# A change to a kernel

A Trainium2 kernel in raw Bass. Each change is traced through the code before it is run; then its result is given, and at the end why.

## The inputs

From the reference program:

~~~python
D_MODEL = 1024
BATCH = 1
SEQ = 256
DEPTH = 2
DA_HEADS = 4
DA_HEAD_DIM = 64
DA_QK_WIDTH = DA_HEADS * 2 * DA_HEAD_DIM
DA_V_WIDTH = DA_HEADS * 2 * DA_HEAD_DIM
MLA_HEADS = 8
MLA_Q_LORA = 384
MLA_KV_LORA = 256
MLA_NOPE = 64
MLA_ROPE = 32
MLA_V = 64
ROPE_THETA = 10000.0
SC_WIDTH = 512
SC_KERNEL = 3
CF_WIDTH = 512
CF_KERNEL = 31
N_BRANCHES = 4
FFN_DIM = 2816
FFN_KERNEL = 3
N_MOD = 6
Q_BLOCK = 128
NORM_EPS = 1e-6
LN_EPS = 1e-5
IN_SIZES = (DA_QK_WIDTH, DA_QK_WIDTH, DA_V_WIDTH,
            MLA_Q_LORA, MLA_KV_LORA, MLA_ROPE,
            SC_WIDTH, SC_WIDTH, SC_WIDTH,
            2 * CF_WIDTH,
            N_BRANCHES * D_MODEL)
IN_WIDTH = (3 * DA_QK_WIDTH + MLA_Q_LORA + MLA_KV_LORA + MLA_ROPE
            + 3 * SC_WIDTH + 2 * CF_WIDTH + N_BRANCHES * D_MODEL)
DEPTH_2 = 4
N_MIXERS = 3
PLE_DIM = 256
D_FF = 2816
EPS = 1e-6
HG_HEADS = 8
HG_DK = D_MODEL // HG_HEADS
HG_DV = D_MODEL // HG_HEADS
HG_CHUNK = 64
ML_HEADS = 4
ML_CHUNK = 64
SW_HEADS = 16
def setup_inputs(seed=0):
    out = dict(first_inputs(seed))
    for name, value in second_inputs(seed + 1).items():
        if name != "x":
            out[name + "_2"] = value
    return out
def setup_inputs(seed=0):
    import zlib
    import numpy as np
    out = dict(_drawn_inputs(seed))
    spreads = {}
    factors = {'g_pre_mix': 3.205,
     'da_lam_q1': 4.409,
     'da_lam_k1': 3.784,
     'da_lam_q2': 6.914,
     'da_lam_k2': 4.092,
     'da_g_subln': 8.0,
     'mla_g_cq': 8.0,
     'mla_g_ckv': 8.0,
     'cf_conv_b': 8.0,
     'cf_ln_g': 8.0,
     'cf_ln_b': 42.404,
     'g_post_mix': 4.383,
     'g_pre_ffn': 3.864,
     'g_post_ffn': 5.083,
     'hg_lower_bounds_2': 3.101,
     'hg_g_norm_2': 4.939,
     'ml_norm_2': 8.0,
     'sw_q_norm_2': 8.0,
     'sw_k_norm_2': 22.756,
     'sw_sinks_2': 23.376}
    for name, (base, spread) in spreads.items():
        noise = np.random.default_rng([zlib.crc32(name.encode()), seed]).standard_normal(out[name].shape)
        drawn = base * np.exp(spread * noise) if base else spread * noise
        out[name] = __import__('jax').numpy.asarray(drawn.astype(out[name].dtype))
    for name, factor in factors.items():
        out[name] = (out[name] * factor).astype(out[name].dtype)
    return out
~~~

## The kernel

This version passes the check below. Parts that the changes do not touch are left out, as marked.

~~~python
import math
from contextlib import ExitStack
import numpy as np
import concourse.bass as bass
from concourse import mybir
F32 = mybir.dt.float32
F32R = mybir.dt.float32r
U32 = mybir.dt.uint32
I32 = mybir.dt.int32
ALU = mybir.AluOpType
ACT = mybir.ActivationFunctionType
AX = mybir.AxisListType.X
D = 1024
T = 256
NC = 8
NF = 22
TILE = 1024
NEG = -1e30
# ... lines 19 to 25 stand in the diff
                    ("hg_lb", 32), ("hg_g_norm", 2), ("ml_b_if", 2), ("ml_norm", 8),
                    ("sw_q_norm", 1), ("sw_k_norm", 1), ("sw_sinks", 16), ("w_if", 64), ("spare", 10)]:
        PARAM_COLS[name] = at
        at += n
    return at
NPAR = _plan_params()
# ... lines 32 to 39 stand in the diff
NCON = _plan_consts()
def constants():
    c = np.zeros((128, NCON), np.float32)
# ... lines 43 to 48 left out
    put("islope", np.tile(inverse[None, :], (128, 1)))
# ... lines 50 to 59 left out
    lev = []
# ... lines 61 to 64 left out
    rot = np.zeros((128, 96), np.float32)
# ... lines 66 to 69 left out
    inv = np.zeros((128, 1), np.float32)
# ... lines 71 to 75 left out
    put("rst", np.tile((np.arange(256) % 64 != 0).astype(np.float32), (128, 1)))
# ... lines 77 to 97 left out
WIN = plan_win()
CF0, DA0, SCU0, SCB0, MLA0, GATE0 = 0, 4, 10, 14, 16, 18
# ... lines 100 to 121 left out
        self.sems, self.count, self.at, self.real = sems, {}, {}, False
    def done(self, name, *key, by=1):
        signal = SEMAPHORE.get(name, name)
        self.count[signal] = self.count.get(signal, 0) + by
# ... lines 126 to 131 left out
    def when(self, name, *key):
        signal = SEMAPHORE.get(name, name)
        return self.sems(signal), self.at[(name, *key)] if self.real else 1
    def step(self, name):
        self.count[name] = self.count.get(name, 0) + 1
# ... lines 137 to 142 left out
    def use(self, bank, *step):
        before, self.freed[bank] = self.freed[bank], step
        return before
class Counting:
    def matmul(self, *a, **k):
        return self
    def transpose(self, *a, **k):
        return self
    def activation(self, *a, **k):
        return self
    def tensor_tensor(self, *a, **k):
        return self
    def tensor_scalar(self, *a, **k):
        return self
    def scalar_tensor_tensor(self, *a, **k):
        return self
# ... lines 159 to 170 left out
    def dma_start(self, *a, **k):
        return self
    def preload_act_table_set(self, *a, **k):
        return self
    def then_inc(self, *a):
        return self
    def wait_ge(self, *a):
        return self
class Pair:
    def __init__(self, hi, lo):
        self.hi, self.lo = hi, lo
    def __getitem__(self, at):
        return Pair(self.hi[at], self.lo[at])
class Operand:
    def __init__(self, both):
        self.both, self.hi, self.lo = both, both[:, 0, :], both[:, 1, :]
# ... lines 187 to 189 left out
    def chunk(self, k):
        return self[:, k * T:(k + 1) * T]
# ... lines 192 to 197 left out
def xk(t, k):
    return t[:, k * T:(k + 1) * T]
class Program:
    def __init__(self, nc, ctx, args, order):
        self.nc, self.args, self.order = nc, args, order
# ... lines 203 to 207 left out
        def sb(name, n, dt=F32):
            return ctx.enter_context(nc.sbuf_tensor(name, [128, n], dt))
        self.m = Marks(sem)
        self.NL, self.NH = 11, 6
        with ExitStack() as inner:
            self.land = inner.enter_context(nc.sbuf_tensor("land", [128, self.NL * TILE], F32))
        self.wlo = sb("wlo", self.NL * TILE, F32R)
# ... lines 215 to 218 left out
        with ExitStack() as inner:
            self.ra1 = inner.enter_context(nc.sbuf_tensor("ra1", [128, 6656], F32R))
            self.fa1 = inner.enter_context(nc.sbuf_tensor("fa1", [128, 11392], F32))
# ... lines 222 to 226 left out
        self.par = sb("par", NPAR)
        self.con = sb("con", NCON)
        self.attn = sb("attn", 1152)
        self.trig = sb("trig", 512)
        self.mod = sb("mod", 96)
        self.tmps = sb("tmps", 10 * 512)
        self.small = sb("small", 704)
        self.sc = sb("sc", 16)
        self.causal = sb("causal", 256, F32R)
        self.bank = ctx.enter_context(nc.psum_tensor("ps", [128, 8 * 512], F32))
        self.ps = [self.bank[:, i * 512:(i + 1) * 512] for i in range(8)]
        self.part, self.ring = {}, {}
# ... lines 239 to 245 stand in the diff
        self.rewind()
    def rewind(self):
        self.banks = Banks()
        self.cursor = {"act": 0, "dve": 0, "pe": 0}
        self.ahead = {"act": 0, "dve": 0}
        self.mods = [n for n, (name, i, kind) in enumerate(self.order) if kind == "mod"]
    def P(self, name, j, rows=128):
        a = PARAM_COLS[name] + j
        return self.par[0:rows, a:a + 1]
    def C(self, name, a, n, p0=0, p1=128):
        a += CONST_COLS[name]
        return self.con[p0:p1, a:a + n]
    def t(self, i, n=512, p0=0, p1=128):
        return self.tmps[p0:p1, i * 512:i * 512 + n]
    def slot(self, n):
        name, i, _ = self.order[n]
        a = self.ring[n] % self.NL * TILE
        return self.land[:, a:a + self.args[name][i].shape[1]]
    def weights(self, n):
        name, i, _ = self.order[n]
        w = self.args[name][i].shape[1]
        a, b = self.part[n] % self.NH * TILE, self.ring[n] % self.NL * TILE
        return Pair(self.whi[:, a:a + w], self.wlo[:, b:b + w])
    def kind(self, engine):
        at = self.cursor[engine]
        return self.order[at][2] if at < len(self.order) else "end"
    def skip(self, engine):
        while self.kind(engine) not in ("split", "end"):
            self.cursor[engine] += 1
    def next(self, engine, name, i):
        n = self.cursor[engine]
        assert self.order[n][:2] == (name, i), (engine, self.order[n], name, i)
        self.cursor[engine] = n + 1
# ... lines 279 to 288 stand in the diff
            sp.dma_start(g.t(4)[64:96, 0:T].bitcast(I32), g.args["positions"].broadcast_to([32, T])).then_inc(
                *D_("positions", by=16))
        elif kind == "pT":
            sp.wait_ge(*W("x", f"hb{i}", 3))
            sp.dma_start(per_layer(g), g.args["pT"][i]).then_inc(*D_("pT", f"pl{i}", by=16))
        elif n in g.ring:
            r = g.ring[n]
# ... lines 296 to 302 stand in the diff
    for p in range(4):
        sp.wait_ge(*W("x", "end", p))
        sp.dma_start(g.args["out"][:, quarter(p)], g.x[:, quarter(p)]).then_inc(*D_("stored", p, by=16))
    sp.wait_ge(*W("stored", 3))
def landed(g, n):
    return g.m.when(f"landed{g.ring[n] % g.NL}", n)
def split_scalar(g, act, upto):
    D_, W = g.m.done, g.m.when
    while g.ahead["act"] < min(upto, len(g.split)):
        i = g.ahead["act"]
        n = g.split[i]
        if i >= g.NH:
            act.wait_ge(*W("tile", g.split[i - g.NH]))
        act.wait_ge(*landed(g, n))
        w = g.weights(n)
        act.activation(w.hi, g.slot(n), ACT.Copy).then_inc(*D_("w_hi", n))
        g.ahead["act"] = i + 1
def split_vector(g, dve, upto):
    D_, W = g.m.done, g.m.when
    while g.ahead["dve"] < min(upto, len(g.split)):
        i = g.ahead["dve"]
        n = g.split[i]
        g.ahead["dve"] = i + 1
        w = g.weights(n)
        dve.wait_ge(*W("w_hi", n))
        dve.tensor_tensor(w.lo, g.slot(n), w.hi.bitcast(F32), ALU.subtract).then_inc(*D_("w_lo", n))
        modulation_vector(g, dve, n)
# ... lines 330 to 351 left out
def mm3(pe, out, w, x, first, last, skip=False):
    pe.matmul(out, w.hi, x.hi, start=first, stop=False, skip_group_check=skip)
    pe.matmul(out, w.hi, x.lo, start=False, stop=False, skip_group_check=skip)
    return pe.matmul(out, w.lo, x.hi, start=False, stop=last, skip_group_check=skip)
# ... lines 356 to 358 left out
        mm = mm3(pe, out, w[:, k * width + col:k * width + col + m], x.chunk(k), k == 0, k == kc - 1)
# ... lines 360 to 362 left out
def proj_tensor(g, pe, name, j, bank, freed, x, ready=None):
    D_, W = g.m.done, g.m.when
    a, b = halves(j)
    ps = g.ps[bank]
    n = take_tensor(g, pe, name, a)
    pe.wait_ge(*W(*g.banks.use(bank, *freed)))
    if ready:
        pe.wait_ge(*W(*ready[0]))
        n2 = take_tensor(g, pe, name, b)
        for k in range(8):
            if k:
                pe.wait_ge(*W(*ready[k]))
# ... lines 375 to 380 left out
        return n2
    group(g, pe, n, 8, 128, 0, ps[:, 0:T], x).then_inc(*D_("tile", n))
# ... lines 383 to 389 stand in the diff
        for i, half in enumerate(halves(j)):
            n = take_tensor(g, pe, name, half)
            if i == 0:
# ... lines 393 to 398 stand in the diff
            if k == 7:
                mm.then_inc(*D_("tile", n))
MISC = 7
def modulation_vector(g, dve, upto):
    D_, W = g.m.done, g.m.when
    while g.mods and g.mods[0] < upto:
        n = g.mods.pop(0)
# ... lines 406 to 416 stand in the diff
NORM_TABLE, GATE_TABLE = "natural_log_exp_and_others", "exp_and_others"
def rsqrt_scalar(g, act, key, y, v):
    D_, W = g.m.done, g.m.when
# ... lines 420 to 422 left out
    act.activation(y, y, ACT.Exp, scale=-0.5).then_inc(*D_("rough", *key))
def rough_scalar(g, act, key, sums, y):
    D_, W = g.m.done, g.m.when
    act.wait_ge(*W(*sums))
    act.activation(y, g.ps[MISC][:, 0:T], ACT.Ln, bias=g.C("eps", 0, 1), scale=1.0 / D).then_inc(*D_("var_ln", *key))
    act.wait_ge(*W("var_ln", *key))
    act.activation(y, y, ACT.Exp, scale=-0.5).then_inc(*D_("rough", *key))
def rsqrt_vector(g, dve, key, out, v, y, z):
    D_, W = g.m.done, g.m.when
    dve.wait_ge(*W("rough", *key))
    dve.tensor_tensor(z, y, y, ALU.mult).then_inc(*D_("newton", *key, 0))
    dve.wait_ge(*W("newton", *key, 0))
    dve.scalar_tensor_tensor(z, z, -0.5, v, ALU.mult, ALU.mult).then_inc(*D_("newton", *key, 1))
    dve.wait_ge(*W("newton", *key, 1))
    dve.scalar_tensor_tensor(out, z, 1.5, y, ALU.add, ALU.mult).then_inc(*D_("factor", *key))
def conv3_vector(g, dve, out, src, name, j, step, key):
    D_, W = g.m.done, g.m.when
    dve.tensor_scalar(out, src[:, 2:258], g.P(name, j + 2 * step), None, ALU.mult).then_inc(*D_("tap", *key, 2))
    dve.wait_ge(*W("tap", *key, 2))
    dve.scalar_tensor_tensor(out, src[:, 1:257], g.P(name, j + step), out, ALU.mult, ALU.add).then_inc(*D_("tap", *key, 1))
    dve.wait_ge(*W("tap", *key, 1))
    dve.scalar_tensor_tensor(out, src[:, 0:256], g.P(name, j), out, ALU.mult, ALU.add).then_inc(*D_("tap", *key, 0))
FIRST = ["m0", "f0", "m1", "f1"]
STAGES = FIRST + [f"{a}{n}" for n in range(4) for a in ("ha", "mx", "hb", "pl")] + ["end"]
AFTER = dict(zip(STAGES, STAGES[1:]))
BEFORE = dict(zip(STAGES[1:], STAGES))
def x_ready(st, p):
    return ("x_in",) if st == "m0" else ("x", st, p)
def quarter(p):
    return slice(p * 512, (p + 1) * 512)
# ... lines 453 to 464 stand in the diff
        act.wait_ge(*W("crow_rows", b))
        act.activation(g.crow[:, b * 512:(b + 1) * 512], g.ps[b][:, :], ACT.Copy).then_inc(*D_("crow", b))
# ... lines 467 to 481 stand in the diff
    pe.wait_ge(*W("consts"))
    for b in range(2):
        pe.wait_ge(*W(*g.banks.use(b, "crow", b)))
        for k in range(4):
            c = g.sc[:, 4 * b + k:4 * b + k + 1].broadcast_to([128, 128])
# ... lines 487 to 492 stand in the diff
    D_, W = g.m.done, g.m.when
    sq = squares_buffer(g, st)
    for p in range(4):
        act.wait_ge(*W(*x_ready(st, p)))
        act.activation(sq[:, quarter(p)], g.x[:, quarter(p)], ACT.Square).then_inc(*D_("square", st, p))
def squares_tensor(g, pe, st):
    D_, W = g.m.done, g.m.when
    sq, ps = squares_buffer(g, st), g.ps[MISC]
# ... lines 501 to 505 left out
    mm.then_inc(*D_("sumsq", st))
# ... lines 507 to 512 left out
def shift_column(g, lay, shift, k):
    return g.mod[:, lay * 48 + shift + k:lay * 48 + shift + k + 1]
def modulated_scalar(g, act, st, lay, shift):
# ... lines 516 to 528 stand in the diff
            *D_("h_hi", st, k))
def var_vector(g, dve, st):
    D_, W = g.m.done, g.m.when
    dve.wait_ge(*W("var_ln", st))
    dve.tensor_scalar(g.small[:, 0:T], g.ps[MISC][:, 0:T], 1.0 / D, 1e-6, ALU.mult, ALU.add).then_inc(*D_("var", st))
def modulated_vector(g, dve, st, gname, lay, shift, scale):
# ... lines 535 to 558 stand in the diff
        if k < 8:
            dve.scalar_tensor_tensor(xk(xr, k), xk(g.x, k), A[:, k:k + 1], r, ALU.mult, ALU.mult).then_inc(
                *D_("normed", st, k))
        if k:
            h = g.h.chunk(k - 1)
            dve.wait_ge(*W("h_hi", st, k - 1))
            dve.scalar_tensor_tensor(h.lo, xk(xr, k - 1), shift_column(g, lay, shift, k - 1), h.hi.bitcast(F32), ALU.add,
                                     ALU.subtract).then_inc(*D_("h", st, k - 1))
# ... lines 567 to 577 left out
def ysquare_scalar(g, act, st, p):
    D_, W = g.m.done, g.m.when
    act.wait_ge(*W(*acc_done(g, st, p)))
    act.activation(g.fa1[:, 2048:4096][:, quarter(p)], g.ps[p][:, :], ACT.Square).then_inc(*D_("ysquare", st, p))
def ygated_scalar(g, act, st, p):
    D_, W = g.m.done, g.m.when
# ... lines 584 to 589 left out
    D_, W = g.m.done, g.m.when
# ... lines 591 to 597 left out
    D_, W = g.m.done, g.m.when
    ps, sq = g.ps[MISC], g.fa1[:, 2048:4096]
# ... lines 600 to 606 left out
def normed_scalar(g, act, st):
    act.preload_act_table_set(NORM_TABLE)
    early = 0 if st[0] == "f" else 2
    for p in range(4):
        ysquare_scalar(g, act, st, p)
        if p == early:
            ygated_scalar(g, act, st, 0)
    ygated_scalar(g, act, st, 1)
    rough_scalar(g, act, ("y", st), ("ysum", st), g.t(8)[:, 0:T])
    ygated_scalar(g, act, st, 2)
    ygated_scalar(g, act, st, 3)
def gate_gain_vector(g, dve, st):
    D_, W = g.m.done, g.m.when
    lay, gname, gate = int(st[1]), *(("g_post_mix", 16) if st[0] == "m" else ("g_post_ffn", 40))
    a, gc = lay * 48 + gate, PARAM_COLS[gname] + lay * 8
    dve.wait_ge(*W("mod", lay * 6 + gate // 8))
    dve.tensor_tensor(g.small[:, 568:576], g.mod[:, a:a + 8], g.par[:, gc:gc + 8], ALU.mult).then_inc(*D_("gate_gain", st))
def normed_vector(g, dve, st):
    D_, W = g.m.done, g.m.when
    v, r = g.small[:, 0:T], g.small[:, T:2 * T]
    ysquare_vector(g, dve, st)
    dve.wait_ge(*W("var_ln", "y", st))
    dve.tensor_scalar(v, g.ps[MISC][:, 0:T], 1.0 / D, 1e-6, ALU.mult, ALU.add).then_inc(*D_("var", "y", st))
    rsqrt_vector(g, dve, ("y", st), r, v, g.t(8)[:, 0:T], g.t(8)[:, T:2 * T])
    dve.wait_ge(*W("factor", "y", st))
def added_vector(g, dve, st, p):
    D_, W = g.m.done, g.m.when
# ... lines 634 to 636 left out
def update_vector(g, dve, st, p):
    D_, W = g.m.done, g.m.when
    s, nx = g.x[:, quarter(p)], AFTER[st]
    if st in FIRST:
        t = g.t(p)
        dve.wait_ge(*W("y_gated", st, p))
        dve.tensor_tensor(v2(t), v2(t), bc2(g.small[:, T:2 * T]), ALU.mult).then_inc(*D_("y_scaled", st, p))
        if p:
            added_vector(g, dve, st, p - 1)
        if p == 3:
            added_vector(g, dve, st, 3)
    elif st[0] == "m":
        dve.wait_ge(*W(*out_ready(g, st, p)))
        dve.tensor_tensor(s, s, g.ps[OUT_BANKS[st][p]][:, :], ALU.add).then_inc(*D_("x", nx, p))
def chunks(name, st):
    return [(name, st, k) for k in range(8)]
# ... lines 653 to 655 left out
    D_, W = g.m.done, g.m.when
# ... lines 657 to 665 left out
        mm = mm3(pe, g.ps[b][:, (m % 2) * T:(m % 2 + 1) * T], g.weights(n[c])[:, a:a + 128], y.chunk(c),
                 p + c == 0 and m % 2 == 0, last and c == 1, skip=True)
# ... lines 668 to 671 left out
def ffn_tensor(g, pe, st, up, up0, down, dn0, R):
    lead = 2
# ... lines 674 to 686 left out
def first_ffn_scalar(g, act, st, lay):
    D_, W = g.m.done, g.m.when
# ... lines 689 to 691 left out
    def chunk(j):
        take_scalar(g, act, "w_up", *halves(lay * 22 + j))
        s, o = g.fa1[:, 5120 + (j % 2) * T:5376 + (j % 2) * T], g.t(j % 2)
        act.wait_ge(*W("tap", st, j, 0))
        act.activation(s, o[:, 0:T], ACT.Silu).then_inc(*D_("silu", st, j))
        p = j // 2
        act.wait_ge(*W("up_read", st, j))
        if p >= 3:
            act.wait_ge(*W("tile", downs[p - 3]))
        act.activation(R[p % 3].chunk(j % 2).hi, o[:, T:2 * T], ACT.Copy).then_inc(*D_("inner_hi", st, j))
# ... lines 702 to 707 left out
def first_ffn_vector(g, dve, st, lay):
    D_, W = g.m.done, g.m.when
    modulated_vector(g, dve, st, "g_pre_ffn", lay, 24, 32)
    R = inner_pairs(g.ra1)
    def chunk(j):
        t = take_vector(g, dve, "w_up", *halves(lay * 22 + j), behind=2)
        o, s, ps = g.t(j % 2), g.fa1[:, 5120 + (j % 2) * T:5376 + (j % 2) * T], g.ps[4 + j % 3]
        dve.wait_ge(*W("tile", t))
        c = lay * 66 + j
        dve.tensor_scalar(o[:, 0:T], ps[:, 0:T], g.P("ffn_conv", c + 44), None, ALU.mult).then_inc(*D_("tap", st, j, 2))
        for n in (1, 0):
            d = 2 - n
            dve.wait_ge(*W("tap", st, j, n + 1))
            dve.scalar_tensor_tensor(o[:, d:T], ps[:, 0:T - d], g.P("ffn_conv", c + 22 * n), o[:, d:T], ALU.mult,
                                     ALU.add).then_inc(*D_("tap", st, j, n))
        catch_up_vector(g, dve, t, 1)
        dve.wait_ge(*W("silu", st, j))
        dve.tensor_tensor(o[:, T:2 * T], s, ps[:, T:2 * T], ALU.mult).then_inc(*D_("up_read", st, j))
        y = R[(j // 2) % 3].chunk(j % 2)
        catch_up_vector(g, dve, t)
        dve.wait_ge(*W("inner_hi", st, j))
        dve.tensor_tensor(y.lo, o[:, T:2 * T], y.hi.bitcast(F32), ALU.subtract).then_inc(*D_("inner", st, j))
# ... lines 730 to 739 left out
BRANCH = ("da_w_o", "mla_w_o", "sc_w_o", "cf_w_o")
# ... lines 741 to 767 left out
        bank = None
# ... lines 769 to 773 left out
MIX = mix_steps()
# ... lines 775 to 788 left out
        self.lam = g.small[:, 512:520]
# ... lines 790 to 795 left out
PROJECTIONS = ("cf", "qk", "mla", "scu", "scb", "gate0", "gate1", "gate2", "gate3")
def mix_projection(st, lay, step, i, bank):
    tiles = {"cf": CF0, "qk": DA0, "mla": MLA0, "scu": SCU0, "scb": SCB0}
    freed = {"cf": ("cfu", st, i), "qk": ("qk", st, i), "mla": ("cc", st, i), "scu": ("scz", st, i),
             "scb": ("sc_gated", st, 2 * i + 1)}
    if step[:4] == "gate":
        b = int(step[4])
        return "w_in", lay * 34 + GATE0 + 4 * b + i, bank, ("gate", st, b, i)
    return "w_in", lay * 34 + tiles[step] + i, bank, freed[step]
def mix_tensor(g, pe, st, lay):
# ... lines 806 to 816 stand in the diff
            modulated_tensor(g, pe, st)
        elif step == "cf":
            proj_tensor(g, pe, *mix_projection(st, lay, step, i, bank), g.h)
        elif step == "lam":
            pe.wait_ge(*W("lam_products", st))
            pe.wait_ge(*W(*g.banks.use(MISC, "lam_exp", st)))
            pe.matmul(g.ps[MISC][:, 0:2], g.C("ones", 0, 128, 0, 64), M.lam[0:64, 0:2], start=True, stop=True).then_inc(
# ... lines 824 to 827 left out
            token_major_tensor(g, pe, "w_in", lay * 34 + DA0 + 4 + i, i, (3, 4), ("v", st))
# ... lines 829 to 836 left out
        elif step == "mla_norm":
            pe.wait_ge(*W("reduced", st, i))
            pe.wait_ge(*W(*g.banks.use(MISC, "var", st, "mla", i)))
            pe.matmul(g.ps[MISC][:, 0:T], g.C("ones", 0, 128), g.t(9)[:, 0:T], start=True, stop=True).then_inc(
# ... lines 841 to 855 left out
        elif step in ("da_scores", "mla_scores"):
            kind = "a" if step == "da_scores" else "b"
# ... lines 858 to 875 left out
        elif step in ("da_turn", "mla_turn"):
            kind = "a" if step == "da_turn" else "b"
# ... lines 878 to 921 left out
        elif step == "ukv":
            if i == 0:
                held = []
# ... lines 925 to 957 left out
def token_major_tensor(g, pe, name, i, part, banks, freed, ready=None):
    D_, W = g.m.done, g.m.when
# ... lines 960 to 975 left out
    D_, W = g.m.done, g.m.when
# ... lines 977 to 981 left out
def exp_scalar(g, act, key, S, ps, cols, scale):
    D_, W = g.m.done, g.m.when
# ... lines 984 to 986 left out
    act.activation(S[:, 128:384], ps[:, 128:384], ACT.Exp, bias=nm[:, 1:2], scale=scale, accum_out=sm[:, 1:2]).then_inc(
        *D_("exp", *key))
def turn_scalar(g, act, st, kind, i):
    D_, W = g.m.done, g.m.when
    act.wait_ge(*W("turned", st, kind, i))
    if i >= 2:
        act.wait_ge(*W("values", st, kind, i - 2))
    act.activation(g.t(6 + i % 2)[:, 0:384], g.ps[5][:, 0:384], ACT.Copy).then_inc(*D_("turn_out", st, kind, i))
def mix_scalar(g, act, st, lay):
    D_, W = g.m.done, g.m.when
    M = MixMemory(g)
    held, last_gate = None, None
    for step, i, bank in MIX:
        ps = g.ps[bank] if bank is not None else None
        if step == "norm":
            modulated_scalar(g, act, st, lay, 0)
        elif step == "cf":
            n = take_scalar(g, act, "w_in", *halves(lay * 34 + CF0 + i))
            act.wait_ge(*W("tile", n))
            if i >= 2:
# ... lines 1007 to 1012 stand in the diff
            n = take_scalar(g, act, "w_in", *halves(lay * 34 + DA0 + i))
# ... lines 1014 to 1078 left out
        elif step == "merge1":
            act.wait_ge(*W("tile", last_gate))
            act.wait_ge(*W("blended", st, i))
            for k in (2 * i, 2 * i + 1):
                act.activation(g.h.chunk(k).hi, xk(M.merged, k), ACT.Copy, scale=0.5).then_inc(*D_("mixed_hi", st, k))
# ... lines 1084 to 1095 left out
        elif step in ("da_turn", "mla_turn"):
            turn_scalar(g, act, st, "a" if step == "da_turn" else "b", i)
        elif step == "da_values":
            act.wait_ge(*W("values", st, "a", i))
            act.activation(xk(M.ya, i), g.ps[6][:, 0:T], ACT.Copy).then_inc(*D_("ya", st, i))
# ... lines 1101 to 1103 left out
            act.activation(g.t(4 + i), M.ya[:, i * 512:(i + 1) * 512], ACT.Square).then_inc(*D_("ya_square", st, i))
        elif step == "ya_norm":
# ... lines 1106 to 1111 stand in the diff
            n = take_scalar(g, act, "mla_w_uq", 4 * lay + i)
            act.wait_ge(*W("tile", n))
            act.wait_ge(*W("scores", st, "a", 3, 1))
            act.activation(M.mq[0:96, 2 * i * T:(2 * i + 2) * T], ps[0:96, :], ACT.Copy).then_inc(*D_("mq", st, i))
        elif step == "ukv":
            if i % 2 == 0:
                held = take_scalar(g, act, "mla_w_ukv", 2 * lay + i // 2)
# ... lines 1119 to 1122 left out
        elif step == "mv":
            act.wait_ge(*(W("tile", held) if i else W("mv_half", st)))
# ... lines 1125 to 1130 left out
        elif step == "cf_apply":
            for j in halves(i):
                act.wait_ge(*W("cf_normed", st, j))
                act.activation(xk(M.cfu, j), xk(M.cfv, j), ACT.Tanh, scale=0.5).then_inc(*D_("cf_tanh", st, j))
# ... lines 1135 to 1157 left out
    D_, W, S_, L_ = g.m.done, g.m.when, g.m.step, g.m.last
# ... lines 1159 to 1164 left out
def low_vector(g, dve, event, out, src, waits, scale=None):
    D_, W = g.m.done, g.m.when
# ... lines 1167 to 1172 left out
    D_, W, S_, L_ = g.m.done, g.m.when, g.m.step, g.m.last
# ... lines 1174 to 1182 left out
        dve.tensor_scalar(p, p, g.C("inv", 0, 1, 64, 96), None, ALU.mult).then_inc(*S_("vector_step"))
# ... lines 1184 to 1203 left out
    D_, W, S_, L_ = g.m.done, g.m.when, g.m.step, g.m.last
# ... lines 1205 to 1218 left out
def mix_vector(g, dve, st, lay):
    D_, W, S_, L_ = g.m.done, g.m.when, g.m.step, g.m.last
# ... lines 1221 to 1223 left out
    held = {}
    for step, i, bank in MIX:
        ps = g.ps[bank] if bank is not None else None
# ... lines 1227 to 1231 left out
            dve.tensor_scalar(gsub, g.P("da_g_subln", lay), 1.0 - lam_init, None, ALU.mult).then_inc(*D_("gsub", st))
# ... lines 1233 to 1240 left out
        elif step == "conv":
            pair, part = divmod(i, 10)
# ... lines 1243 to 1248 left out
                    dve.tensor_scalar(xk(M.cfv, j), M.cu[:, j, 0:256], g.P("cf_conv", lay * 124 + j),
                                      g.P("cf_conv_b", lay * 4 + j), ALU.mult, ALU.add).then_inc(*D_("conv", st, j, 0))
# ... lines 1251 to 1254 left out
                    dve.scalar_tensor_tensor(o, M.cu[:, j, n:n + 256], g.P("cf_conv", lay * 124 + 4 * n + j), o, ALU.mult,
                                             ALU.add).then_inc(*D_("conv", st, j, n))
# ... lines 1257 to 1260 left out
            dve.tensor_scalar(nlam, nlam, -lam_init, None, ALU.add).then_inc(*D_("lam", st))
# ... lines 1262 to 1324 left out
        elif step in ("merge0", "merge3"):
# ... lines 1326 to 1430 left out
    D_, W = g.m.done, g.m.when
# ... lines 1432 to 1439 left out
    D_, W = g.m.done, g.m.when
    act.wait_ge(*W("x", st, p))
    for k in halves(p):
        act.activation(g.h.chunk(k).hi, xk(g.x, k), ACT.Identity, scale=g.P("norm_gains", which * 8 + k)).then_inc(
            *D_("h_hi", st, k))
def square_scalar(g, act, st, p):
    D_, W = g.m.done, g.m.when
# ... lines 1447 to 1449 left out
    before = BEFORE[st]
# ... lines 1451 to 1462 left out
    if before in FIRST:
# ... lines 1464 to 1484 left out
    D_, W = g.m.done, g.m.when
# ... lines 1486 to 1490 left out
    before = BEFORE[st]
# ... lines 1492 to 1534 left out
    if before in FIRST:
# ... lines 1536 to 1548 left out
    D_, W = g.m.done, g.m.when
# ... lines 1550 to 1555 left out
    D_, W = g.m.done, g.m.when
# ... lines 1557 to 1560 left out
    if BEFORE[st] in FIRST:
        ysquare_tensor(g, pe, BEFORE[st])
def norm2_tensor(g, pe, st):
    D_, W = g.m.done, g.m.when
# ... lines 1565 to 1570 left out
    D_, W = g.m.done, g.m.when
# ... lines 1572 to 1584 left out
    D_, W = g.m.done, g.m.when
# ... lines 1586 to 1599 left out
    D_, W = g.m.done, g.m.when
# ... lines 1601 to 1630 left out
    D_, W = g.m.done, g.m.when
# ... lines 1632 to 1657 left out
    D_, W = g.m.done, g.m.when
# ... lines 1659 to 1685 left out
        elif t in (1, 3, 6):
# ... lines 1687 to 1697 left out
    D_, W = g.m.done, g.m.when
# ... lines 1699 to 1720 left out
    D_, W = g.m.done, g.m.when
# ... lines 1722 to 1730 left out
        mm = mm3(pe, g.ps[OUT_BANKS[st][m // 2]][:, m % 2 * T:m % 2 * T + T], g.weights(g.out_tile)[:, b % 8 * 128:b % 8 * 128 + 128],
                 z.chunk(k), k == 0 and m % 2 == 0, k == 7, skip=True)
# ... lines 1733 to 1750 left out
    D_, W = g.m.done, g.m.when
# ... lines 1752 to 1758 left out
    D_, W = g.m.done, g.m.when
# ... lines 1760 to 1764 left out
    D_, W = g.m.done, g.m.when
# ... lines 1766 to 1781 left out
        bank = None
# ... lines 1783 to 1817 left out
    D_, W = g.m.done, g.m.when
# ... lines 1819 to 2716 left out
def ple_tensor(g, pe, st, layer):
# ... lines 2718 to 2739 left out
    for i in range(2):
        gate = take_tensor(g, pe, "ple_gate", 8 * layer + 6 + i)
# ... lines 2742 to 2870 left out
def build(nc: bass.Bass, args, order):
    with ExitStack() as ctx:
        g = Program(nc, ctx, args, order)
        count = Counting()
# ... lines 2875 to 2904 left out
def layout(i):
    par = [cols(i["c"]), cols(i["g_pre_mix"]), cols(i["b_ada"]),
# ... lines 2907 to 2914 left out
    par = np.concatenate([np.asarray(p) for p in par], 1)
    assert par.shape == (128, NPAR)
    def kn(ws, n, plan=None):
        return np.stack([tiles_kn(w, c) for w in ws for c in (plan or [_span(a, n) for a in range(0, w.shape[1], n)])])
    def ada(ws):
        tiles = [w[:, a:a + 128] for w in ws for a in range(0, w.shape[1], 128)]
        return np.stack([np.ascontiguousarray(t.T) for t in tiles])
# ... lines 2922 to 2937 left out
    def mixed(ws, plan, by_rows):
        tiles = []
        for w in ws:
            for j, c in enumerate(plan):
                if j not in by_rows:
                    tiles += [tiles_kn(w, c[:128]), tiles_kn(w, c[128:])]
                elif (j - by_rows[0]) % 2 == 0:
                    tiles += [tiles_kn(w[a:a + 256], c + plan[j + 1]) for a in range(0, 1024, 256)]
        return np.stack(tiles)
    gu = [_span(a, 128) for b in range(0, 2816, 128) for a in (b, 2816 + b)]
    fours = [_span(256 * a, 256) for a in range(16)]
    out = {
        "params": par, "consts": constants(), "positions": np.asarray(i["positions"]),
# ... lines 2951 to 2957 stand in the diff
        "w_mix_out": kn(i["w_mix_out"], 128), "w_up": kn(i["w_up"], 0, gu), "w_down": ko(i["w_down"]),
        "w_gu": kn(np.asarray(i["w_ffn_gu_2"]).reshape(8, 1024, 5632), 0, gu),
# ... lines 2960 to 2966 left out
def weight_order():
# ... lines 2968 to 2973 left out
    def ride(first, columns, before=6):
        rest, columns, done = out[first:], list(columns), 0
# ... lines 2976 to 2987 left out
    def ffn_tiles(up, up0, down, dn0):
        for p in range(NF // 2):
            pairs(up, *[up0 + j for j in halves(p)])
# ... lines 2991 to 3000 stand in the diff
        for step, i, bank in MIX:
            if step in tiles:
# ... lines 3003 to 3011 left out
                add("mla_w_uq", lay * 4 + i)
            elif step == "ukv" and i % 2 == 0:
# ... lines 3014 to 3019 stand in the diff
        ride(first, *((range(40, 80),) if lay == 0 else (range(88, 96), 22)))
    for layer in range(4):
        j = layer // 3
        second_ffn_tiles(2 * layer)
        first = len(out)
# ... lines 3025 to 3042 left out
        first = len(out)
# ... lines 3044 to 3050 left out
def kernel(**inputs):
# ... lines 3052 to 3055 left out
    args = {k: nc.dram_tensor(k, v.shape, mybir.dt.from_np(v.dtype), kind="ExternalInput").ap() for k, v in arrays.items()}
    args["out"] = nc.dram_tensor("out", (128, 2048), F32, kind="ExternalOutput").ap()
# ... lines 3058 to 3061 left out
~~~

## The check

Each version is built for the chip and then run in the instruction-level simulator with its race detector on. The run must end, and the outputs must be finite and agree with the reference within bounds. A version can fail by a data race, a semaphore race, a deadlock, NaN or inf, wrong values, a read of memory that it has not written, or a refusal by the build. The simulator fills memory that was never written with NaN and refuses most reads of bytes that still belong to an earlier tile.

## Change 1, to the kernel above

~~~diff
--- before.py
+++ after.py
@@ -19,7 +19,7 @@
 PARAM_COLS = {}
 def _plan_params():
     at = 0
-    for name, n in [("c", 8), ("g_pre_mix", 16), ("b_ada", 96), ("lam", 8), ("da_g_subln", 2),
+    for name, n in [("c", 8), ("g_pre_mix", 16), ("b_ada", 96), ("lam", 8), ("da_g_subln", 2), ("early", 0),
                     ("mla_g_cq", 6), ("mla_g_ckv", 4), ("sc_conv", 24), ("cf_conv", 248),
                     ("cf_conv_b", 8), ("cf_ln_g", 8), ("cf_ln_b", 8), ("g_post_mix", 16),
                     ("g_pre_ffn", 16), ("ffn_conv", 132), ("g_post_ffn", 16), ("norm_gains", 128),
@@ -32,8 +32,8 @@
 CONST_COLS = {}
 def _plan_consts():
     at = 0
-    for name, n in [("ident", 128), ("ones", 128), ("islope", 16), ("qscale", 8), ("room", 104), ("mask", 128), ("dist3", 384),
-                    ("maskT", 128), ("lev", 192), ("rot", 96), ("inv", 1), ("rst", 256), ("eps", 1), ("spare", 14)]:
+    for name, n in [("ident", 128), ("ones", 128), ("eps", 1), ("early", 0), ("islope", 16), ("qscale", 8), ("room", 104), ("mask", 128), ("dist3", 384),
+                    ("maskT", 128), ("lev", 192), ("rot", 96), ("inv", 1), ("rst", 256), ("spare", 14)]:
         CONST_COLS[name] = at
         at += n
     return at
@@ -239,7 +239,7 @@
         for n, (name, i, kind) in enumerate(order):
             if kind == "split":
                 self.part[n] = len(self.part)
-            if kind in ("split", "mod"):
+            if kind in ("split", "mod", "shift"):
                 self.ring[n] = len(self.ring)
         self.index = {(name, i): n for n, (name, i, kind) in enumerate(order)}
         self.split, self.rung = list(self.part), list(self.ring)
@@ -279,10 +279,16 @@
         return n
 def sync_program(g, sp):
     D_, W = g.m.done, g.m.when
-    sp.dma_start(g.par[:, :], g.args["params"]).then_inc(*D_("params", by=16))
+    early = PARAM_COLS["early"]
+    sp.dma_start(g.par[:, 0:early], g.args["params"][:, 0:early]).then_inc(*D_("params", by=16))
     for n, (name, i, kind) in enumerate(g.order):
         if kind == "consts":
-            sp.dma_start(g.con[:, :], g.args["consts"]).then_inc(*D_("consts", by=16))
+            a = CONST_COLS["early"]
+            sp.dma_start(g.con[:, 0:a], g.args["consts"][:, 0:a]).then_inc(*D_("consts", by=16))
+        elif kind == "more":
+            a = CONST_COLS["early"]
+            sp.dma_start(g.par[:, early:NPAR], g.args["params"][:, early:NPAR]).then_inc(*D_("more_params", by=16))
+            sp.dma_start(g.con[:, a:NCON], g.args["consts"][:, a:NCON]).then_inc(*D_("more_consts", by=16))
         elif kind == "xT":
             sp.dma_start(g.x[:, :], g.args["xT"]).then_inc(*D_("x_in", by=16))
         elif kind == "positions":
@@ -296,7 +302,9 @@
             if r >= g.NL:
                 before = g.rung[r - g.NL]
                 if before in g.part:
-                    sp.wait_ge(*W("tile", before))
+                    sp.wait_ge(*W("w_lo" if n < g.index["more", 0] and kind != "split" else "tile", before))
+                elif g.order[before][2] == "shift":
+                    sp.wait_ge(*W("shift_sum", g.order[before][1]))
                 else:
                     sp.wait_ge(*W("ada", g.order[before][1]))
             sp.dma_start(g.slot(n), g.args[name][i]).then_inc(*D_(f"landed{r % g.NL}", n, by=16))
@@ -383,7 +391,7 @@
     n = take_tensor(g, pe, name, b)
     group(g, pe, n, 8, 128, 0, ps[:, T:2 * T], x).then_inc(*D_("tile", n))
     return n
-def lead_tensor(g, pe, projections, x, ready):
+def lead_tensor(g, pe, projections, x, ready, shifts=False):
     D_, W = g.m.done, g.m.when
     parts = []
     for name, j, bank, freed in projections:
@@ -393,6 +401,8 @@
                 pe.wait_ge(*W(*g.banks.use(bank, *freed)))
             parts.append((n, i, g.ps[bank][:, i * T:(i + 1) * T]))
     for k in range(8):
+        if shifts and 0 < k < 7:
+            shift_tensor(g, pe, k + 1)
         pe.wait_ge(*W(*ready[k]))
         for n, i, out in parts:
             mm = mm3(pe, out, g.weights(n)[:, k * 128:(k + 1) * 128], x.chunk(k), k + i == 0, k == 7, skip=True)
@@ -406,11 +416,11 @@
         name, i, kind = g.order[n]
         w = g.slot(n)
         dve.wait_ge(*landed(g, n))
-        if i == 0:
+        if i == 8:
             dve.wait_ge(*W("crow", 1))
         dve.scalar_tensor_tensor(w, w, 1.0, g.crow[:, :], ALU.mult, ALU.mult, accum_out=g.mod[:, i:i + 1]).then_inc(
             *D_("ada", i))
-        if i % 8 == 7:
+        if i % 8 == 7 and i > 15:
             a, b = i - 7, PARAM_COLS["b_ada"] + i - 7
             dve.wait_ge(*W("ada", i))
             dve.tensor_tensor(g.mod[:, a:a + 8], g.mod[:, a:a + 8], g.par[:, b:b + 8], ALU.add).then_inc(*D_("mod", i // 8))
@@ -453,12 +463,39 @@
 def start_scalar(g, act):
     D_, W = g.m.done, g.m.when
     c = PARAM_COLS["c"]
+    act.preload_act_table_set(NORM_TABLE)
     act.wait_ge(*W("params"))
     act.activation(g.small[:, 570:578], g.par[:, c:c + 8], ACT.Exp, scale=-1.0).then_inc(*D_("c_exp"))
-    act.wait_ge(*W("consts"))
+    row_scalar(g, act)
+def more_scalar(g, act):
+    D_, W = g.m.done, g.m.when
+    act.wait_ge(*W("more_params"))
+    act.wait_ge(*W("more_consts"))
     act.activation(g.causal[:, 0:128], g.C("ident", 0, 128), ACT.Copy)
     act.activation(g.causal[:, 128:256], g.C("mask", 0, 128), ACT.Copy).then_inc(*D_("causal"))
-    row_scalar(g, act)
+def first_norm_scalar(g, act):
+    D_, W = g.m.done, g.m.when
+    A, base, xr = g.small[:, 560:568], g.small[:, 578:586], g.fa1[:, 0:2048]
+    squares_scalar(g, act, "m0")
+    split_scalar(g, act, 2)
+    rough_scalar(g, act, ("m0",), ("sumsq", "m0"), g.t(8)[:, 0:T])
+    for k in range(9):
+        if k:
+            act.wait_ge(*W("shift", k - 1))
+            act.wait_ge(*W("normed", "m0", k - 1))
+            act.activation(g.h.chunk(k - 1).hi, xk(xr, k - 1), ACT.Identity, bias=g.mod[:, k - 1:k]).then_inc(
+                *D_("h_hi", "m0", k - 1))
+        if k < 8:
+            act.wait_ge(*W("base_gain"))
+            act.wait_ge(*W("ada", 8 + k))
+            act.activation(A[:, k:k + 1], g.mod[:, 8 + k:9 + k], ACT.Identity, scale=g.P("g_pre_mix", k),
+                           bias=base[:, k:k + 1]).then_inc(*D_("chunk_gain", k))
+            act.wait_ge(*W("shift_sum", k))
+            act.activation(g.mod[:, k:k + 1], g.ps[5 + k % 2][:, k:k + 1], ACT.Identity, bias=g.P("b_ada", k)).then_inc(
+                *D_("shift", k))
+        if k == 0:
+            split_scalar(g, act, 4)
+    split_scalar(g, act, 6)
 def row_scalar(g, act):
     D_, W = g.m.done, g.m.when
     for b in range(2):
@@ -467,15 +504,43 @@
 def start_vector(g, dve):
     D_, W, S_, L_ = g.m.done, g.m.when, g.m.step, g.m.last
     c, s = PARAM_COLS["c"], g.small[:, 570:578]
-    a = PARAM_COLS["cf_conv"]
+    b, gc = PARAM_COLS["b_ada"] + 8, PARAM_COLS["g_pre_mix"]
     dve.wait_ge(*W("params"))
-    dve.tensor_scalar(g.par[:, a:a + 248], g.par[:, a:a + 248], 0.5, None, ALU.mult).then_inc(*D_("cf_taps"))
+    dve.scalar_tensor_tensor(g.small[:, 578:586], g.par[:, b:b + 8], 1.0, g.par[:, gc:gc + 8], ALU.add, ALU.mult).then_inc(
+        *D_("base_gain"))
     dve.wait_ge(*W("c_exp"))
     dve.tensor_scalar(s, s, 1.0, None, ALU.add).then_inc(*D_("c_plus"))
     dve.wait_ge(*W("c_plus"))
     dve.reciprocal(s, s).then_inc(*D_("c_sig"))
     dve.wait_ge(*W("c_sig"))
     dve.tensor_tensor(g.sc[:, 0:8], g.par[:, c:c + 8], s, ALU.mult).then_inc(*D_("c_silu"))
+def first_norm_vector(g, dve):
+    D_, W = g.m.done, g.m.when
+    A, r, xr = g.small[:, 560:568], g.small[:, T:2 * T], g.fa1[:, 0:2048]
+    split_vector(g, dve, 1)
+    var_vector(g, dve, "m0")
+    rsqrt_vector(g, dve, ("m0",), r, g.small[:, 0:T], g.t(8)[:, 0:T], g.t(8)[:, T:2 * T])
+    split_vector(g, dve, 2)
+    modulation_vector(g, dve, g.index["w_ada", 8] + 1)
+    dve.wait_ge(*W("x_in"))
+    dve.wait_ge(*W("factor", "m0"))
+    for k in range(8):
+        dve.wait_ge(*W("chunk_gain", k))
+        dve.scalar_tensor_tensor(xk(xr, k), xk(g.x, k), A[:, k:k + 1], r, ALU.mult, ALU.mult).then_inc(
+            *D_("normed", "m0", k))
+        if k == 0:
+            split_vector(g, dve, 4)
+        if k < 7:
+            modulation_vector(g, dve, g.index["w_ada", 9 + k] + 1)
+        h = g.h.chunk(k)
+        dve.wait_ge(*W("h_hi", "m0", k))
+        dve.scalar_tensor_tensor(h.lo, xk(xr, k), g.mod[:, k:k + 1], h.hi.bitcast(F32), ALU.add, ALU.subtract).then_inc(
+            *D_("h", "m0", k))
+    split_vector(g, dve, 6)
+    a = PARAM_COLS["cf_conv"]
+    dve.wait_ge(*W("more_params"))
+    dve.wait_ge(*W("more_consts"))
+    dve.tensor_scalar(g.par[:, a:a + 248], g.par[:, a:a + 248], 0.5, None, ALU.mult).then_inc(*D_("cf_taps"))
 def start_tensor(g, pe):
     D_, W = g.m.done, g.m.when
     pe.wait_ge(*W("c_silu"))
@@ -487,6 +552,17 @@
             mm = pe.matmul(g.ps[b][:, k * 128:(k + 1) * 128], c, g.C("ident", 0, 128), start=True, stop=True)
         mm.then_inc(*D_("crow_rows", b))
     squares_tensor(g, pe, "m0")
+    for k in range(2):
+        shift_tensor(g, pe, k)
+def shift_tensor(g, pe, k):
+    D_, W = g.m.done, g.m.when
+    n, bank = g.index["w_shift", k], 5 + k % 2
+    w = g.slot(n)
+    pe.wait_ge(*landed(g, n))
+    pe.wait_ge(*W(*g.banks.use(bank, "shift", k)))
+    for c in range(8):
+        mm = pe.matmul(g.ps[bank][:, k:k + 1], w[:, c * 128:(c + 1) * 128], g.sc[:, c:c + 1], start=c == 0, stop=c == 7)
+    mm.then_inc(*D_("shift_sum", k))
 def squares_buffer(g, st):
     return g.fa1[:, 2048:4096] if st in FIRST else g.fa2[:, 13056:15104]
 def squares_scalar(g, act, st):
@@ -516,13 +592,11 @@
     D_, W = g.m.done, g.m.when
     xr = g.fa1[:, 0:2048]
     if st == "m0":
-        act.preload_act_table_set(NORM_TABLE)
-    else:
-        normed_scalar(g, act, BEFORE[st])
+        first_norm_scalar(g, act)
+        return
+    normed_scalar(g, act, BEFORE[st])
     squares_scalar(g, act, st)
     rough_scalar(g, act, (st,), ("sumsq", st), g.t(8)[:, 0:T])
-    if st == "m0":
-        split_scalar(g, act, 4)
     for k in range(8):
         act.wait_ge(*W("normed", st, k))
         act.activation(g.h.chunk(k).hi, xk(xr, k), ACT.Identity, bias=shift_column(g, lay, shift, k)).then_inc(
@@ -535,24 +609,18 @@
     D_, W = g.m.done, g.m.when
     xr, v, r, A = g.fa1[:, 0:2048], g.small[:, 0:T], g.small[:, T:2 * T], g.small[:, 560:568]
     a, gc = lay * 48 + scale, PARAM_COLS[gname] + lay * 8
-    if st != "m0":
-        normed_vector(g, dve, BEFORE[st])
-        for p in range(4):
-            update_vector(g, dve, BEFORE[st], p)
     if st == "m0":
-        modulation_vector(g, dve, g.index["w_ada", 12])
-        var_vector(g, dve, st)
-        modulation_vector(g, dve, g.split[0])
+        first_norm_vector(g, dve)
+        return
+    normed_vector(g, dve, BEFORE[st])
+    for p in range(4):
+        update_vector(g, dve, BEFORE[st], p)
     dve.wait_ge(*W("mod", lay * 6 + max(shift, scale) // 8))
     dve.tensor_scalar(A, g.mod[:, a:a + 8], 1.0, None, ALU.add).then_inc(*D_("gain_1", st))
     dve.wait_ge(*W("gain_1", st))
     dve.tensor_tensor(A, A, g.par[:, gc:gc + 8], ALU.mult).then_inc(*D_("gain", st))
-    if st != "m0":
-        var_vector(g, dve, st)
+    var_vector(g, dve, st)
     rsqrt_vector(g, dve, (st,), r, v, g.t(8)[:, 0:T], g.t(8)[:, T:2 * T])
-    if st == "m0":
-        split_vector(g, dve, 2)
-        dve.wait_ge(*W("x_in"))
     dve.wait_ge(*W("factor", st))
     dve.wait_ge(*W("gain", st))
     for k in range(9):
@@ -806,11 +874,13 @@
     D_, W = g.m.done, g.m.when
     M = MixMemory(g)
     held, y_squares = None, 0
-    lead = [s for s in MIX if s[0] in PROJECTIONS][:2 if lay else 1]
+    lead = [s for s in MIX if s[0] in PROJECTIONS][:2]
     for step, i, bank in MIX:
         ps = g.ps[bank] if bank is not None else None
         if (step, i, bank) == lead[0]:
-            lead_tensor(g, pe, [mix_projection(st, lay, *s) for s in lead], g.h, chunks("h", st))
+            lead_tensor(g, pe, [mix_projection(st, lay, *s) for s in lead], g.h, chunks("h", st), lay == 0)
+            if lay == 0:
+                pe.wait_ge(*W("more_consts"))
         if (step, i, bank) in lead:
             continue
         if step == "norm":
@@ -1007,6 +1077,8 @@
                 act.wait_ge(*W("cfu", st, i - 2))
             act.activation(g.t(2 + i % 2)[:, 0:T], ps[:, T:2 * T], ACT.Tanh, scale=0.5).then_inc(*D_("cf_gate", st, i))
         elif step == "lam":
+            if lay == 0:
+                more_scalar(g, act)
             act.wait_ge(*W("lam_sums", st))
             act.activation(M.lam[:, 2:4], g.ps[MISC][:, 0:2], ACT.Exp).then_inc(*D_("lam_exp", st))
         elif step == "qk":
@@ -1106,6 +1178,7 @@
             rsqrt_scalar(g, act, (st, "ya", i), g.t(8), g.t(4 + i))
         elif step == "ya_apply":
             act.wait_ge(*W("ya_normed", st, i))
+            act.wait_ge(*W("tile", g.index[BRANCH[2], lay * 4 + 3]))
             w = slice(i * 512, (i + 1) * 512)
             act.activation(M.Z[0][:, w].hi, M.ya[:, w], ACT.Copy).then_inc(*D_("z_hi", st, 0, i))
         elif step == "uq":
@@ -2951,7 +3024,7 @@
         "xT": np.ascontiguousarray(np.asarray(i["x"])[0].T.reshape(8, 128, 256).transpose(1, 0, 2)).reshape(128, 2048),
         "pT": np.ascontiguousarray(np.asarray(i["p_2"])[:, 0].transpose(0, 2, 1).reshape(4, 2, 128, 256)
                                    .transpose(0, 2, 1, 3)).reshape(4, 128, 512),
-        "w_ada": ada(i["w_ada"]), "w_in": mixed(i["w_in"], WIN, (DA0 + 4, DA0 + 5)),
+        "w_ada": ada(i["w_ada"]), "w_shift": kn(np.asarray(i["w_ada"])[:1, :, 0:1024], 128), "w_in": mixed(i["w_in"], WIN, (DA0 + 4, DA0 + 5)),
         "w_mc": kn(i["w_in"], 0, [_span(2048, 128)]), "w_kr": kn(i["w_in"], 0, [_span(2112, 96)]),
         "da_w_o": kn(i["da_w_o"], 256), "mla_w_o": kn(i["mla_w_o"], 256), "sc_w_o": kn(i["sc_w_o"], 256),
         "cf_w_o": kn(i["cf_w_o"], 256), "mla_w_uq": kn(i["mla_w_uq"], 192), "mla_w_ukv": kn(i["mla_w_ukv"], 512),
@@ -2991,10 +3064,6 @@
             if p:
                 pairs(down, dn0 + p - 1)
         pairs(down, dn0 + NF // 2 - 1)
-    out.append(("consts", 0, "consts"))
-    out.extend(("w_ada", i, "mod") for i in range(16))
-    out.insert(7, ("xT", 0, "xT"))
-    out.append(("positions", 0, "positions"))
     tiles = {"cf": CF0, "qk": DA0, "v": DA0 + 4, "mla": MLA0, "scu": SCU0, "scb": SCB0}
     for lay in range(2):
         first = len(out)
@@ -3014,6 +3083,15 @@
                 add("mla_w_ukv", lay * 2 + i // 2)
             elif step == "out":
                 pairs("w_mix_out", lay * 4 + i)
+        if lay == 0:
+            lead, rest = out[first:first + 4], out[first + 4:]
+            out[first:] = [("consts", 0, "consts"), ("xT", 0, "xT"), *lead[:2], ("w_ada", 8, "mod"), ("w_shift", 0, "shift"),
+                           *lead[2:]]
+            for k in range(1, 8):
+                out.extend([("w_ada", 8 + k, "mod"), ("w_shift", k, "shift")])
+            out.extend([*rest[:2], ("more", 0, "more"), ("positions", 0, "positions")])
+            first = len(out)
+            out.extend(rest[2:])
         ride(first, range(16, 40) if lay == 0 else range(80, 88))
         first = len(out)
         ffn_tiles("w_up", lay * 22, "w_down", lay * 11)
~~~

### Trace

1. The diff in order.
 - `_plan_params`/`_plan_consts`: zero-width `early` markers, and `eps` moves forward.
 - Program: kind `"shift"` gets a ring slot.
 - `sync_program`: params and consts are each split into two DMAs (`more_params`, `more_consts`), and slot reuse gets new waits (`w_lo`, `shift_sum`).
 - `lead_tensor`: `shift_tensor(k+1)` is placed between chunks.
 - `modulation_vector`: the `crow` wait moves to `i == 8`, and the bias add runs only for `i > 15`.
 - `start_scalar`, `more_scalar`, `first_norm_scalar`: new ACT sequence using `small` 560:568 and 578:586, `mod` and banks 5 and 6.
 - `start_vector`, `first_norm_vector`: `base_gain`, per-chunk normalisation, and `cf_taps` at the end.
 - `shift_tensor`: fp32 matmuls from `land` into banks 5 and 6.
 - Modulated functions: m0 branches out to the new functions.
 - `mix_tensor`: lead of two projections in layer 0, plus a `more_consts` wait. `mix_scalar`: `more_scalar` at `lam`, and one extra `tile` wait at `ya_apply`.
 - Layout and order: `w_shift` is added, and the weight stream is rearranged at layer 0.

2. Early columns. Params: 8+16+96+8+2 = 130, so `c`, `g_pre_mix` and `b_ada` are in the first DMA. Consts: 128+128+1 = 257, so `ident`, `ones` and `eps` are in the first DMA. ACT no longer waits on `consts` directly; does `rough_scalar` read `eps` unordered? It waits `sumsq`, which PE signals after `pe.wait_ge(*W("consts"))`. That closes it.

3. Arithmetic of the gain. ACT computes `mod[8+k]*g_pre_mix[k] + base[k]` with base = (b_ada[8+k]+1)*g_pre_mix[k], equal to the old (mod+b+1)*g. ACT waits `base_gain` and `ada 8+k`. The shift is a sum over c of w_shift chunk c against `sc[:, c]`, giving [128,1], plus `P("b_ada", k)`. `kn(...[:1, :, 0:1024], 128)` gives eight [128,1024] tiles, which fit one slot each. Skipping the bias add for i ≤ 15 removes only `mod` marks 0 and 1; the printed waits with a printed index ask for others (`gate_gain` 2, f0 4). The values hold.

4. Handshake of the chunks. Question: does the DVE/ACT/PE ring lock? DVE trip 0: `chunk_gain 0` (ada 8 already issued), `normed 0`, ada 9, then `h_hi 0`. ACT trip 0 needs `shift_sum 0`, issued in `start_tensor`. ACT trip 1 signals `h_hi 0` first and then waits `ada 9`, which DVE issued before its `h_hi 0` wait. ACT trip 2 needs `shift_sum 2`; PE issues it at k=1, before waiting h 1, and needs only `shift 0` for bank 5. Trip 7 needs `shift_sum 7`, issued by PE at k=6 after h 5's matmuls; `h_hi 5` came in ACT trip 6. No cycle here. The banks in `MIX` are left out, so whether a lead bank is 5 or 6 cannot be tested.

5. Ring numbering before `more`. `out[first:]` gives lead0=0, lead1=1, ada8=2, shift0=3, lead2=4, lead3=5, ada9=6, shift1=7, ada10=8, shift2=9, ada11=10, shift3=11, ada12=12, shift4=13, ada13=14, shift5=15, ada14=16, shift6=17, ada15=18, shift7=19, rest0=20, rest1=21. With `self.NL` = 11, shift3 takes slot 0, last used by lead0; ada12 takes slot 1 (lead1); shift5 and ada14 take slots 4 and 5 (lead2, lead3).

6. What orders those landings? For r=11, `before` is lead0, which is in `g.part`. n is below `g.index["more", 0]` and kind is `"shift"`, so the wait is `W("w_lo", before)`, not `"tile"`. Is the slot free after `w_lo`? `land` is allocated as `self.NL * TILE` F32 inside an inner `ExitStack` that closes, and then `self.wlo = sb("wlo", self.NL * TILE, F32R)` takes the released space at the same size. `weights(n)` places the low half at `b = self.ring[n] % self.NL * TILE`, the very slot offset used by `slot(n)`. So `split_vector` writes `w.lo` in place over the landed tile. The slot is not dead after `w_lo`: it now holds the low operand.

7. Who reads lead0's low half? `lead_tensor` calls `mm3(... g.weights(n)[:, k * 128:(k + 1) * 128] ...)`, whose third matmul takes `w.lo`, for k = 0 to 7. `tile` for lead0 is signalled only at k == 7. The `w_lo` mark for lead0 comes from `split_vector(g, dve, 1)`, the first thing DVE does in `first_norm_vector`, before h 0 exists. SP can issue the shift3 DMA into slot 0 as soon as the nine preceding landings are issued; nothing among their waits mentions PE's lead matmuls.

8. Could some other edge order the two? Shift3's `landed` is awaited by `shift_tensor(3)`, called at k=2. That orders the DMA before the k ≥ 2 matmuls, which then read w_shift bytes as lead0's low half: wrong data. The k=0 and k=1 reads of slot 0 have no edge to the DMA in either direction. PE waits h 0, h 1 and shift 2's landing, none of which follows shift3's landing, and the DMA waits only `w_lo`. The Trainium skill says the completion semaphore is the ordering an author has for a DMA. The read and the write are unordered on every schedule. Slot 1 with ada12 behaves alike: its `landed` is awaited only by DVE in trip 3. Slots 4 and 5 repeat it.

9. Would SP lock before reaching r=11? Indices 0 to 10 have no reuse wait. `w_lo` lead0 needs ACT's `split_scalar(g, act, 2)`, reached after the squares, with landing 0 first in order. Nothing cyclic. DVE's early `modulation_vector` needs only ada8 at r=2. The build meets no printed illegal operand: `shift_tensor` uses fp32 SBUF operands into PSUM, and `sc` and the [128,1] scalars are fp32.

10. Remaining places. Slots of ada and shift tiles wait `ada` or `shift_sum`, the last reader of each. `cf_taps` waits `more_params` before scaling. `more_scalar` waits both late DMAs. The PE wait on `more_consts` follows the lead. No further printed fault.

11. Weighing. The forecast rests on slots 0, 1, 4 and 5: DMAs released by `w_lo` overwrite the low halves that PE still reads through k = 7. Wrong values would follow on a chip as well, but in the check the unordered write and read of the same SBUF bytes is met first and does not depend on timing. The race detector should report a data race.

Verdict before the run: it fails with a data race (chance of passing: 3 in 100).

### Result

The version failed with a data race.

~~~text
RaceCondition: Single-core race (core 0)
READ(wlo) without proper synchronization with prior op WRITE(land) that updates s_landed0 to 32, but this READ only waited on s_landed0 >= 16. The prior op is SDMA packets on HWDGE queue of SP (qSPDynamicHW) engines 0,1,2,3,4,5,6,7,8,9,10,11,12,13,14,15 (#14 on engine 0).
Prior Instruction I-67 :  SP DMACopy wait:S[s_w_lo]>=1 out=[dt.float32@land_set:[[11264, 128], [1, 1024]]] in=[dt.float32@w_shift_set+393216:[[1024, 128], [1, 1024]]] queue=qSPDynamicHW mode=Copy oob_is_err=True cce_op=AluOpType.bypass single_packet=False ant_dge_precooked=True  update:S[s_landed0]+=16
Current Instruction I-15986 :  PE Matmult out=[dt.float32@ps_set:[[4096, 128], [1, 256]]] in=[dt.float32r@h_set:[[4096, 128], [1, 256]], dt.float32r@wlo_set:[[11264, 128], [1, 128]]] start_tensor_calc=False stop_tensor_calc=False tile_size=(128, 128) tile_position=(0, 0) 
~~~

## Trying a fix

Steps 5 to 7 found this. I-67 writes `w_shift_set+393216`, tile 3 of 131072 elements, as landing 11; its `s_w_lo` count 1 is lead0's, and it raises `s_landed0` to 32. I-15986 reads `wlo_set` columns 0 to 127 in slot 0, having waited for 16.

~~~diff
--- before.py
+++ after.py
@@ -303,5 +303,5 @@
                 before = g.rung[r - g.NL]
                 if before in g.part:
-                    sp.wait_ge(*W("w_lo" if n < g.index["more", 0] and kind != "split" else "tile", before))
+                    sp.wait_ge(*W("tile", before))
                 elif g.order[before][2] == "shift":
                     sp.wait_ge(*W("shift_sum", g.order[before][1]))
@@ -3086,8 +3086,8 @@
         if lay == 0:
             lead, rest = out[first:first + 4], out[first + 4:]
-            out[first:] = [("consts", 0, "consts"), ("xT", 0, "xT"), *lead[:2], ("w_ada", 8, "mod"), ("w_shift", 0, "shift"),
-                           *lead[2:]]
-            for k in range(1, 8):
-                out.extend([("w_ada", 8 + k, "mod"), ("w_shift", k, "shift")])
+            stream = []
+            for k in range(8):
+                stream.extend([("w_ada", 8 + k, "mod"), ("w_shift", k, "shift")])
+            out[first:] = [("consts", 0, "consts"), ("xT", 0, "xT"), *stream[:9], *lead, *stream[9:]]
             out.extend([*rest[:2], ("more", 0, "more"), ("positions", 0, "positions")])
             first = len(out)
~~~

Waiting for `tile` alone would lock, since shift3 is needed before lead0's `tile`. With nine modulation tiles first, the leads take landings 9 to 12, and landings 13 to 19 reuse landings 2 to 8, all `ada` or `shift_sum`. Landings 20 and 21 wait for lead tiles. `split_vector(g, dve, 1)` now also runs ada 8 to 12, whose landings need no reuse wait. The left-out bank plan and a race hidden by the first remain the risks. Chance of passing: 76 in 100.

The patched version passed the check.

The run confirms that the new order, in which landings 13 to 19 reuse only modulation and shift slots, passes together with the wait for `tile`; nothing was run on a chip. The patch cures the fault. With the new order no modulation or shift tile before `more` follows a lead tile in its slot. The only early tiles that do are landings 20 and 21, whose kind is `"split"`, and the old line already gave them `tile`. So the `w_lo` branch would never be taken: the first hunk changes no wait of the patched program, the order alone removes the race, and the restored wait was not tested alone. The price is in the order: lead0 and lead1 land after nine others instead of first, the landings of lead2 and lead3 now wait for `ada` 8 and `shift_sum` 0, and ada 8 to 12 run before `var_vector`.

## Why change 1 failed

The low half lies in the landed tile's own bytes, so `w_lo` marks them as written, not as read. The slot is free only at `tile`, which follows the last k; the code shows this, and the message agrees. Before the change every reuse of a split slot waited for `tile`.

A chip is harmed: `shift_tensor(3)` waits for its landing at k = 2, so the later low-half matmuls of lead0 read `w_shift` bytes.

The trace in hindsight. The forecast was right and its cause is the real one; steps 6 to 8 decided it. Step 7 is false in "the nine preceding landings": eleven landings, ring numbers 0 to 10, precede shift 3, besides its `w_lo` wait. Step 4 left the lead banks in `MIX` open. The patched version does not change them and passes the check, so the simulator finds no fault there in it. The further pairs at slots 1, 4 and 5 that step 8 names are not in the message, and no run shows them. In the patched version slots 4 and 5 hold no lead tile, and slot 1 is reused after its lead tile only once `tile` is marked.

To carry over. When the wait that frees a DMA slot is moved to an earlier mark, check whether the step behind that mark writes its result into the same bytes, perhaps through an alias. If it does, the slot is free only after the last reader of that result: wait for that reader or for a mark ordered after it, and check that the reader does not itself need the DMA that waits.
